# A change to a kernel

A Trainium2 kernel in raw Bass for eight cores. Each change is traced through the code before it is run; then its result is given, and at the end why.

## The inputs

From the reference program:

~~~python
D_MODEL = 1024
BATCH = 16
SEQ = 2048
DEPTH = 1
HEAD_DIM = 64
ATTN_HEADS = 8
ATTN_WIDTH = ATTN_HEADS * HEAD_DIM
ROPE_DIM = HEAD_DIM // 4
ROPE_THETA = 500000.0
DILATED_PATTERNS = ((128, 1), (512, 4), (2048, 16))
HG_HEADS = 4
HG_EXPAND = 128
HG_VDIM = 128
HG_KDIM = HG_HEADS * HG_EXPAND
HG_WIDTH = HG_HEADS * HG_VDIM
HG_CHUNK = 64
MIX_WIDTH = ATTN_WIDTH + HG_WIDTH
IN_SIZES = (ATTN_WIDTH, ATTN_WIDTH, ATTN_WIDTH, HG_KDIM, HG_KDIM, HG_WIDTH, HG_WIDTH)
IN_COLS = sum(IN_SIZES)
D_FF = 2816
EPS = 1e-6
NEG_INF = -1e30
def setup_inputs(seed: int = 0) -> dict:
    key = jax.random.key(seed)
    ks = jax.random.split(key, 20)
    f32 = jnp.float32
    def nrm(k, shape, fan_in):
        return jax.random.normal(k, shape, f32) * (fan_in ** -0.5)
    def gain(k, shape):
        return 1.0 + 0.02 * jax.random.normal(k, shape, f32)
    return {
        'x': jax.random.normal(ks[0], (BATCH, SEQ, D_MODEL), f32),
        'ffn1_norm': gain(ks[1], (DEPTH, D_MODEL)),
        'ffn1_w1': nrm(ks[2], (DEPTH, D_MODEL, D_FF), D_MODEL),
        'ffn1_w3': nrm(ks[3], (DEPTH, D_MODEL, D_FF), D_MODEL),
        'ffn1_w2': nrm(ks[4], (DEPTH, D_FF, D_MODEL), D_FF),
        'mix_norm': gain(ks[5], (DEPTH, D_MODEL)),
        'w_in': nrm(ks[6], (DEPTH, D_MODEL, IN_COLS), D_MODEL),
        'q_norm': gain(ks[7], (DEPTH, HEAD_DIM)),
        'k_norm': gain(ks[8], (DEPTH, HEAD_DIM)),
        'hg_lb_logits': 0.1 * jax.random.normal(ks[9], (DEPTH + 1, HG_KDIM), f32),
        'hg_out_norm': gain(ks[10], (DEPTH, HG_VDIM)),
        'w_out': nrm(ks[11], (DEPTH, MIX_WIDTH, D_MODEL), MIX_WIDTH),
        'ffn2_norm': gain(ks[12], (DEPTH, D_MODEL)),
        'ffn2_w1': nrm(ks[13], (DEPTH, D_MODEL, D_FF), D_MODEL),
        'ffn2_w3': nrm(ks[14], (DEPTH, D_MODEL, D_FF), D_MODEL),
        'ffn2_w2': nrm(ks[15], (DEPTH, D_FF, D_MODEL), D_FF),
    }
~~~

## The kernel

This version passes the check below. Parts that the changes do not touch are left out, as marked.

~~~python
import numpy as np
import ml_dtypes
from collections import deque
from contextlib import ExitStack
import concourse.bass as bass
import concourse.mybir as mybir
from concourse.bass_utils import run_bass_kernel_spmd
F32 = mybir.dt.float32
BF16 = mybir.dt.bfloat16
AF = mybir.ActivationFunctionType
ALU = mybir.AluOpType
AX = mybir.AxisListType
# ... lines 13 to 19 left out
FILL = {"qk": 2, "att": 1, "ig": 0, "hg": 5, "gap": 4}
# ... lines 21 to 26 left out
SEMS = (
# ... lines 28 to 34 left out
    "d_wqkv", "q_mm", "q_va", "q_sq", "q_dv", "q_e", "q_rs", "q_tp", "q_qe", "q_ke", "v_one", "s_v", "d_v1", "d_v2",
    "s_mm", "a_exp", "a_msk", "pv", "o_e", "o_o", "s_den", "d_r8", "o_rc", "s_r8", "d_rb", "o_n0", "o_nm", "s_mx_0", "s_mx_1",
    "d_wi", "d_wg", "ig_mm", "ig_a", "ig_d", "d_wf", "d_wq", "hf_mm", "hq_mm", "h_t", "m_h", "h_af", "h_bt", "h_z", "h_P", "h_S",
    "h_R", "h_kk", "h_kd", "h_qd", "hk_tp", "h_kc", "h_at", "h_am", "h_st", "h_ch", "h_sb", "h_po", "h_sq", "h_e", "h_rs",
    "h_on", "h_ot", "h_oe", "s_ot",
# ... lines 40 to 45 left out
        self.sem = sem
        self.seen = {}
    def wait_ge(self, name, v):
        if v > self.seen.get(name, 0):
            self.e.wait_ge(self.sem[name], v)
            self.seen[name] = v
# ... lines 52 to 80 left out
GROUPS = attention_groups()
NSTEP = len(GROUPS)
NPV = NSTEP - 4
LAST = [max(k for k in range(NSTEP) if GROUPS[k][0] == b) for b in range(4)]
class Plan:
# ... lines 86 to 104 left out
    def group(self, bank=None):
        if bank is None:
            bank = min((b for b in range(3) if self.free_at[b] is not None), key=lambda b: self.free_at[b])
# ... lines 108 to 116 left out
        for p in range(passes):
            for c in range(NFC):
                out.append((kind, c, kind == 0 and s == 0 and p == 0))
    return out
def sequence_2():
    out = []
    for kind, s in ((0, 0), (0, 1), (1, 0), (1, 1)):
        for c in range(4):
            for d in range(8):
                out.append((kind, s, c, d if c % 2 == 0 else 7 - d))
    return out
def loads_2():
    loads, use, last, there, seen = [], [], {}, [], set()
    for g, (kind, s, c, d) in enumerate(GROUP2):
        mine = []
        for half in range(2):
            b = (kind, d, half)
            hit = [n for n in there if loads[n][0] == b]
            if hit:
                n = hit[0]
                there.remove(n)
            else:
                n = len(loads)
                old = there.pop(0) if len(there) == R2 else None
                loads.append((b, kind == 0 and b not in seen, n if old is None else loads[old][2], old))
                seen.add(b)
            there.append(n)
            last[n] = g
            mine.append(n)
        use.append(mine)
    return loads, use, last
SEQ13 = sequence_13()
GROUP2 = sequence_2()
LOAD2, USE2, LAST2 = loads_2()
KIND2 = min(n for n in range(len(LOAD2)) if LOAD2[n][0][0] == 1)
class Walk:
    def __init__(self, C, eng):
        self.C = C
        self.e = eng
        self.q = Queue(eng, C.sem)
        self.pl = Plan()
    def enter(self, conds):
        for name, v in conds:
            self.q.wait_ge(name, v)
    def setup(self): pass
    def tables(self): pass
    def wo_convert(self): pass
    def convert(self, n): pass
    def w13_load(self, n): pass
    def w13_keep(self, n): pass
    def w2_load(self, m): pass
    def w2_keep(self, m): pass
    def h1(self, u, j, bank, need, n, th): pass
    def h3(self, u, b1, j, bank, need, n, c, th): pass
    def xr_load(self, g): pass
    def w2(self, g, bank, need, th, part): pass
    def w2_out(self, g, j, bank): pass
    def x_load(self, it): pass
    def rs_load(self, it): pass
    def square(self, job, k, src, ready, quick, free): pass
    def xo_done(self): pass
    def sums(self, job, j, bank, free): pass
    def spread(self, job): pass
    def rs_store(self, job): pass
    def scale(self, it): pass
    def wqkv_load(self, s, a): pass
    def v_ones(self, s): pass
    def qkv(self, s, a, dt): pass
    def qk_dve(self, s, a, dt): pass
    def qk_turn(self, s, a, dt, free): pass
    def v_store(self, s, a): pass
    def v_load(self, s, a): pass
# ... lines 189 to 194 stand in the diff
    def chunk_mul(self, s, a, b): pass
    def ig_load(self, s, i): pass
    def ig(self, s, tt): pass
    def wf_load(self, s, h): pass
    def wq_load(self, s, h): pass
    def hg_init(self, s): pass
    def hg_f(self, s, b): pass
    def hg_gates(self, s, b): pass
    def hg_q(self, s, b): pass
    def hg_keys(self, s, b): pass
    def hg_kt(self, s, b): pass
    def hg_att(self, s, b): pass
    def hg_state(self, s, b): pass
    def hg_chain(self, s, b): pass
    def hg_po(self, s, b): pass
# ... lines 210 to 215 stand in the diff
    def wo(self, s, c, d): pass
    def finish(self): pass
def new_job(E, acc):
    E.pl.jobs += 1
    E.pl.acc_of[E.pl.jobs - 1] = acc
    return E.pl.jobs - 1
def squares(E, job, k, src, ready):
    pl = E.pl
    acc = pl.acc_of[job]
    free = None
    if k == 0:
        old = pl.last_on.get(acc)
        if old is not None:
            for f in list(pl.fins):
                if f[1] == old:
                    finish(E, f)
            free = pl.fin_mm[old]
        pl.last_on[acc] = job
    quick = ready is None and src["first"] is not None
    E.square(job, k, src, ready, quick, free)
    pl.sq += 1
    if k > 0 and quick:
        pl.ad0 += 1
    elif k > 0:
        pl.ad += 1
    pl.acc[job] = ("n_a0", pl.ad0) if quick else ("n_ad", pl.ad)
def finish(E, f):
    pl = E.pl
    pl.fins.remove(f)
    finish_sum(E, f[1])
    if f[2] is not None:
        push_scale(E, *f[2])
def finish_sum(E, job):
    pl = E.pl
    k = pl.complete()
    pl.fin_at[job] = pl.fin
    if pl.own_bank:
        E.sums(job, k, 3, pl.b3)
        pl.ev += 1
        pl.b3 = [("f_ev", pl.ev)]
    else:
        bank, need = pl.group()
        E.sums(job, k, bank, [("f_ev", need)])
        pl.ev += 1
        pl.free_at[bank] = pl.ev
    pl.fin += 1
    pl.fin_mm[job] = k + 1
    if job >= 2:
        pl.stores.append([3, job])
def push_squares(E, c, job, first=None):
    for k in range(8):
        E.pl.items.append({"what": "sq", "x": "x", "c": c, "k": k, "job": job, "first": None if first is None else 8 * first + k})
    if first is not None:
        E.pl.items.append({"what": "fin", "job": job})
def push_scale(E, src, c, job, gain, kind, at, waits=(), first=None):
    pl = E.pl
    n = pl.bc
    pl.bc += 1
    for k in range(8):
        pl.items.append({"what": "sc", "x": src, "c": c, "k": k, "job": job, "gain": gain, "dst": (kind, at), "n": n, "waits": waits,
                         "first": None if first is None else 8 * first + k})
def tick(E, force=False):
    pl = E.pl
    pl.ticks += 1
    if pl.items:
        it = pl.items[0]
        ready = it["what"] == "fin" or it["first"] is not None or ("i" in it and (force or pl.ticks >= it["asked"] + RXT))
        if ready:
            pl.items.popleft()
            if it["what"] == "fin":
                finish_sum(E, it["job"])
                E.spread(it["job"])
            elif it["what"] == "sq":
                squares(E, it["job"], it["k"], it, None)
                if it["first"] is None:
# ... lines 291 to 294 left out
            else:
                E.scale(it)
                pl.sc += 1
                if it["first"] is None:
# ... lines 299 to 307 left out
    for it in pl.items:
        if it["what"] == "fin" or pl.held == RXT:
            break
        if it["first"] is None and "i" not in it:
# ... lines 312 to 320 left out
def sums_due(E, step=1):
# ... lines 322 to 342 left out
def w2_ahead(E, upto=len(LOAD2)):
    pl = E.pl
    while pl.l2 < min(upto, pl.w2_lim) and (LOAD2[pl.l2][3] is None or LOAD2[pl.l2][3] in pl.free2):
# ... lines 346 to 435 left out
                E.w2_out(g, done, bank)
                pl.ev += 1
                pl.free_at[bank] = pl.ev
                _, _, c, d = GROUP2[g]
                pl.xs[4 * s + c, d] = ("s_xr_%d" % (g % RX), 16 * (g // RX + 1))
                if kind == 0:
                    squares(E, job, k, E.C.xr[g % RX], ("f_ev", pl.ev))
                    pl.xr_sq[g] = pl.sq
                if g + 2 < g_end:
                    E.xr_load(g + 2)
                if k == 7 and kind == 0:
                    pl.fins.append([3, job, ("xs", c, job, 1, "hTm", c) if s == 0 and c >= 2 else None])
                    pl.sjob[4 * s + c] = job
                yield
def fill(E, n):
    pl = E.pl
    for _ in range(n):
        if pl.stream is None:
            return
        try:
            next(pl.stream)
        except StopIteration:
            pl.stream = None
            return
        pl.pieces += 1
        pl.left -= 1
        if pl.converting and pl.pieces % 3 == 0 and pl.nconv < NFC + 16:
            E.convert(pl.nconv)
            pl.nconv += 1
        sums_due(E)
        if pl.pieces % 2 == 0 or len(pl.items) > 2:
            tick(E)
def fill_all(E):
    while E.pl.stream is not None:
        fill(E, 1)
def chain_step(E):
    pl = E.pl
    for item in list(pl.chain):
        age, s, a, b = item
        if age == 2:
            E.chunk_r8(s, a, b)
        elif age == 4:
            E.chunk_rc(s, a, b)
        elif age == 5:
            E.chunk_rb(s, a, b)
        elif age == 7:
            E.chunk_mul(s, a, b)
            pl.chain.remove(item)
            continue
        item[0] += 1
def mixing(E, s):
    pl = E.pl
    for a in range(4):
        for dt in range(9):
            if dt < 8:
                while dt // 2 + 4 * s not in pl.hTm:
                    if (pl.fins or pl.stores) and pl.stream is not None:
                        fill(E, 1)
                    else:
                        sums_due(E)
                    tick(E, True)
                E.qkv(s, a, dt)
            fill(E, 1 if FILL["qk"] else 0)
            if dt < 8:
                E.qk_dve(s, a, dt)
            fill(E, FILL["qk"] - 1 if FILL["qk"] else 0)
            if dt >= 1:
                E.qk_turn(s, a, dt - 1, pl.b3)
                pl.b3 = [("q_ke", (s * 4 + a) * 8 + dt)]
            chain_step(E)
        E.v_store(s, a)
        if a < 3:
# ... lines 508 to 513 stand in the diff
            if k == 4:
# ... lines 515 to 527 stand in the diff
    fill(E, FILL["gap"])
    E.enter([("o_nm", 16 * (s + 1)), ("pv", 4 * NPV * (s + 1)), ("s_mx_0", 16 * 8 * (s + 1)), ("s_mx_1", 16 * 8 * (s + 1))])
    E.enter(pl.b3)
    pl.own_bank = False
    E.wf_load(s, 0)
    E.wq_load(s, 0)
    for tt in range(16):
        E.ig(s, tt)
        fill(E, FILL["ig"])
    E.enter([("ig_a", 32 * (s + 1)), ("ig_d", 16 * (s + 1))])
    E.hg_init(s)
    E.hg_f(s, 0)
    fill(E, 1)
    E.hg_gates(s, 0)
    E.hg_q(s, 0)
    fill(E, 1)
    E.hg_keys(s, 0)
    E.hg_kt(s, 0)
    fill(E, 1)
    n = FILL["hg"]
    pl.converting = s == 0
    for b in range(17):
        if b < 16:
            E.hg_att(s, b)
            E.hg_state(s, b)
        if b < 15:
            E.hg_f(s, b + 1)
            if b in (2, 6, 10):
                E.wf_load(s, b // 4 + 1)
        if b >= 1:
            E.hg_on(s, b - 1)
        if b == 15:
            E.wo_load(s, 1)
        fill(E, n - 5 if n else 0)
        if b < 16:
            E.hg_chain(s, b)
        if b == 15:
            E.mt_load(s, 1)
        fill(E, 1 if n else 0)
        if b >= 1:
            E.hg_ot(s, b - 1)
# ... lines 569 to 574 stand in the diff
                E.wq_load(s, b // 4 + 1)
        if b < 16:
            E.hg_po(s, b)
        if b < 15:
            E.hg_keys(s, b + 1)
        if b < 16:
            E.hg_sq(s, b)
        if b == 15:
            for i in range(4):
                E.xo_load(32 * s + i)
        fill(E, 2 if n else 0)
        if b < 15:
            E.hg_kt(s, b + 1)
        if b == 14:
            E.wo_load(s, 0)
            E.mt_load(s, 0)
        fill(E, 1 if n else 0)
    pl.converting = False
    while pl.left > 24:
        fill(E, 1)
    w13_ahead(E, pl.lag13 + R13)
    pl.own_bank, pl.b3 = True, [("h_oe", 16 * (s + 1))]
    for i in range(4, 6):
        E.xo_load(32 * s + i)
    if s == 0:
        push_scale(E, "xs", 4, pl.sjob[4], 1, "hTm", 4, [("hf_mm", 16), ("hq_mm", 16)])
    job = None
    for i in range(32):
        x, c, d = 32 * s + i, i // 8, i % 8
        if d == 0:
            job = new_job(E, 1 + c % 2)
        E.wo(s, c, d)
        pl.xs[4 * s + c, d] = ("s_xo_%d" % (x % RXO), 16 * (x // RXO + 1))
        squares(E, job, d, E.C.xo[x % RXO], ("wo_ev", x + 1))
        pl.xo_sq[x] = pl.sq
        if d == 7 and c + 2 < 4:
            E.mt_load(s, c + 2)
        if i + 6 < 32:
            E.xo_load(x + 6)
        if d == 7:
            pl.wjob[4 * s + c] = job
            pl.fins.append([4, job, ("xs", 4 * s + c, job, 2, "hT", c, [("f_mm", pl.mm)]) if c < (1 if s == 0 else 2) else None])
        if s == 0 and i == 24:
            push_scale(E, "xs", 5, pl.sjob[5], 1, "hTm", 5, [("wo_mm", 24)])
        if pl.stream is not None:
            fill(E, 1)
        else:
            sums_due(E)
        tick(E)
    fill_all(E)
    if s == 0:
        push_scale(E, "xs", 6, pl.sjob[6], 1, "hTm", 6, [("wo_mm", 32)])
        push_scale(E, "xs", 7, pl.sjob[7], 1, "hTm", 7,
                   [("wo_ev", 32), ("n_sq", pl.sq)] + [("s_xo_%d" % k, 64) for k in range(RXO)])
    else:
        E.xo_done()
def program(E):
    pl = E.pl
    pl.xjob, pl.sjob, pl.wjob, pl.xr_sq, pl.xo_sq = {}, {}, {}, {}, {}
    E.setup()
    w13_ahead(E, R13 - 1)
    for c in range(2):
        pl.xjob[c] = new_job(E, c)
        push_squares(E, c, pl.xjob[c], c)
        push_scale(E, "x", c, pl.xjob[c], 0, "hT", c, (), c)
    def next_first(kind, s, nh, nxt):
        def after(p):
            free = [("f_mm", pl.mm)]
            if (p + 1) * nh < 4:
                for i in range(nh):
                    c = 4 * s + (p + 1) * nh + i
                    push_scale(E, "x" if kind == 0 else "xs", c, pl.xjob[c] if kind == 0 else pl.wjob[c], 0 if kind == 0 else 2, "hT", i, free)
            elif nxt is not None:
# ... lines 648 to 658 left out
    fill(E, 7)
# ... lines 660 to 665 left out
class Tensor(Walk):
    def h1(self, u, j, bank, need, n, th):
        C, q, e = self.C, self.q, self.e
# ... lines 669 to 675 left out
        C, q, e = self.C, self.q, self.e
# ... lines 677 to 681 left out
        C, q, e = self.C, self.q, self.e
# ... lines 683 to 690 left out
        C, q, e = self.C, self.q, self.e
# ... lines 692 to 699 left out
        C, q, e = self.C, self.q, self.e
# ... lines 701 to 703 left out
    def qkv(self, s, a, dt):
        C, q, e = self.C, self.q, self.e
        N = (s * 4 + a) * 8 + dt
        q.wait_ge("d_wqkv", 16 * (s * 4 + a + 1))
        if dt < 2:
            q.wait_ge("a_exp", 2 * NSTEP * (s * 4 + a))
            q.wait_ge("o_e", 4 * (s * 4 + a))
            q.wait_ge("o_o", 4 * (s * 4 + a))
# ... lines 712 to 721 left out
        C, q, e = self.C, self.q, self.e
# ... lines 723 to 730 left out
    def scores(self, s, a, k):
        C, q, e = self.C, self.q, self.e
        P = s * 4 + a
# ... lines 734 to 745 left out
    def values(self, s, a, k):
        if k < 4:
            return
        C, q, e = self.C, self.q, self.e
        P = s * 4 + a
        b, tiles, pvs, m = GROUPS[k]
        V = P * NPV + k - 4
        q.wait_ge("o_e", 4 * P + b)
        q.wait_ge("o_o", 4 * P + b)
        q.wait_ge("d_v1" if pvs[0][0] == 1 else "q_va", 16 * (P + 1) if pvs[0][0] == 1 else 8 * (P + 1))
        q.wait_ge("a_msk", 2 * (NSTEP * P + k) + 2)
        for n, (ten, tile, c0, w, cols, first) in enumerate(pvs):
            for h in range(2):
                ins = e.matmul(C.ps[:, 6 + h, cols], lhsT=C.Vaug[ten][:, tile, 64 * h:64 * h + 128], rhs=C.pt[h][V % 3][:, c0:c0 + w],
                               start=first, stop=False, skip_group_check=True)
        if k in LAST:
            q.wait_ge("d_v2", 16 * (P + 1))
            for r in range(16):
                for h in range(2):
                    ins = e.matmul(C.ps[:, 6 + h, r:r + 497:16], lhsT=C.Vaug[2][:, r, 64 * h:64 * h + 128],
# ... lines 766 to 768 left out
        C, q, e = self.C, self.q, self.e
# ... lines 770 to 782 left out
    def hg_f(self, s, b):
        C, q, e = self.C, self.q, self.e
        B, h = 16 * s + b, b // 4
        q.wait_ge("d_wf", 16 * (4 * s + h + 1))
        q.wait_ge("h_kc", B)
        if b >= 3:
            q.wait_ge("h_oe", B - 2)
# ... lines 790 to 794 left out
        C, q, e = self.C, self.q, self.e
        B, h = 16 * s + b, b // 4
# ... lines 797 to 802 left out
    def hg_kt(self, s, b):
        C, q, e = self.C, self.q, self.e
        B = 16 * s + b
        q.wait_ge("h_kk", B + 1)
        if b >= 2:
            q.wait_ge("h_oe", B - 1)
# ... lines 809 to 812 left out
        C, q, e = self.C, self.q, self.e
        B = 16 * s + b
# ... lines 815 to 820 left out
        C, q, e = self.C, self.q, self.e
        B, h = 16 * s + b, b // 4
# ... lines 823 to 830 left out
        C, q, e = self.C, self.q, self.e
        B, h = 16 * s + b, b // 4
# ... lines 833 to 847 left out
    def hg_ot(self, s, b):
        C, q, e = self.C, self.q, self.e
        B = 16 * s + b
        q.wait_ge("h_on", 4 * (B + 1))
        q.wait_ge("h_t", min(B + 3, 16 * (s + 1)))
        q.wait_ge("h_kc", min(B + 2, 16 * (s + 1)))
        for i in range(4):
            ins = e.transpose(out=C.psb[3][:, i, :], in_=C.on[:, i, :], identity=C.ident)
        ins.then_inc(C.sem["h_ot"], 1)
    def wo(self, s, c, d):
        C, q, e = self.C, self.q, self.e
# ... lines 859 to 862 left out
        q.wait_ge("h_oe", 16 * (s + 1))
# ... lines 864 to 867 left out
        ins.then_inc(C.sem["wo_mm"], 1)
class Scalar(Walk):
    def tables(self):
        C, q, e = self.C, self.q, self.e
        q.wait_ge("c_v", 1)
        e.activation(out=C.lbt[:, 0:4], in_=C.lbt[:, 0:4], func=AF.Tanh, scale=0.5).then_inc(C.sem["c_a"], 1)
    def h1(self, u, j, bank, need, n, th):
        C, q, e = self.C, self.q, self.e
        q.wait_ge("f_ev", self.pl.tu.get(u - 2, 0))
        q.wait_ge("f_mm", j + 1)
        e.activation(out=C.ft[u % 2][:, :], in_=C.ps[:, bank, :], func=AF.Tanh, scale=0.5).then_inc(C.sem["f_tanh"], 1)
    def square(self, job, k, src, ready, quick, free):
        C, q, e, pl = self.C, self.q, self.e, self.pl
        if ready is None:
            q.wait_ge(*C.x_there(src))
            src = C.x_tile(src)
        else:
            q.wait_ge(*ready)
        if k == 0:
            dst = C.acc[pl.acc_of[job]]
            if free is not None:
                q.wait_ge("f_mm", free)
        elif quick:
            dst = C.sqb[pl.ad0 % 2]
            q.wait_ge("n_a0", pl.ad0 - 1)
        else:
            dst = C.sqb[pl.ad % 2]
            q.wait_ge("n_a0", pl.ad0)
            q.wait_ge("n_ad", pl.ad - 1)
        e.activation(out=dst[:, :], in_=src[:, :], func=AF.Square, scale=1.0 / 32.0).then_inc(C.sem["n_sq"], 1)
    def qkv(self, s, a, dt):
        C, q, e = self.C, self.q, self.e
        P = s * 4 + a
        N = P * 8 + dt
        q.wait_ge("v_one", s + 1)
        q.wait_ge("pv", NPV * P)
        q.wait_ge("d_v2", 16 * P)
        q.wait_ge("d_v1", 16 * P)
        q.wait_ge("q_mm", 2 * N + 2)
        b0 = 4 + 2 * (dt % 2)
        e.copy(out=C.Vaug[0].rearrange("p t (k d) -> p t k d", d=64)[:, 2 * dt:2 * dt + 2, 0:3:2, :],
               in_=C.ps[:, b0:b0 + 2, 256:384].rearrange("p t (k d) -> p t k d", d=64)).then_inc(C.sem["q_va"], 1)
        q.wait_ge("q_dv", 7 * (N - 1) + 1)
        e.activation(out=C.sq[:, :, :], in_=C.ps[:, b0:b0 + 2, 0:256], func=AF.Square, scale=0.125).then_inc(C.sem["q_sq"], 1)
    def qk_turn(self, s, a, dt, free):
        C, q, e = self.C, self.q, self.e
        P = s * 4 + a
        N = P * 8 + dt
        q.wait_ge("c_v", 6)
        q.wait_ge("s_mm", 2 * NSTEP * P)
        q.wait_ge("q_tp", N + 1)
        e.activation(out=C.qT[:, dt * 256:(dt + 1) * 256].rearrange("p (a b) -> p a b", b=128), in_=C.psb[3][:, 0:2, :], func=AF.Identity,
                     scale=C.gqk[:, 0:1]).then_inc(C.sem["q_qe"], 1)
        e.copy(out=C.kT[:, dt * 256:(dt + 1) * 256].rearrange("p (a b) -> p a b", b=128), in_=C.psb[3][:, 2:4, :]).then_inc(C.sem["q_ke"], 1)
    def scores(self, s, a, k):
        C, q, e = self.C, self.q, self.e
        P = s * 4 + a
        K = NSTEP * P + k
        w = sum(t[4] for t in GROUPS[k][1])
        for h in range(2):
            q.wait_ge("s_mm", 2 * K + 1 + h)
            if k < 4:
                q.wait_ge("pv", NPV * P)
                dst = C.P3[:, h, 4 * k:4 * k + 4, :].rearrange("p r t -> p (r t)")
            else:
                V = P * NPV + k - 4
                q.wait_ge("pv", V - 2)
                dst = C.pt[h][V % 3][:, 0:w]
            e.activation(out=dst, in_=C.ps[:, 4 + h, 0:w], func=AF.Exp, scale=0.125).then_inc(C.sem["a_exp"], 1)
    def chunk_out(self, s, a, b):
        C, q, e = self.C, self.q, self.e
        P = s * 4 + a
        X = 4 * P + b
# ... lines 941 to 946 stand in the diff
        q.wait_ge("ig_mm", m + 1)
        e.copy(out=C.vtm[:, tt, :], in_=C.ps[:, 3 + (2 * tt) % 5, :]).then_inc(C.sem["ig_a"], 1)
        q.wait_ge("ig_mm", m + 2)
        q.wait_ge("ig_d", 16 * s + tt - 1)
        e.activation(out=C.tg[tt % 2][:, :], in_=C.ps[:, 3 + (2 * tt + 1) % 5, :], func=AF.Tanh, scale=0.5).then_inc(C.sem["ig_a"], 1)
    def hg_f(self, s, b):
        C, q, e = self.C, self.q, self.e
        B = 16 * s + b
        q.wait_ge("hf_mm", B + 1)
        q.wait_ge("h_kk", B)
        e.activation(out=C.t[:, :], in_=C.ps[:, 3, :], func=AF.Tanh, scale=0.5).then_inc(C.sem["h_t"], 1)
    def hg_kt(self, s, b):
        C, q, e = self.C, self.q, self.e
        B = 16 * s + b
        q.wait_ge("hk_tp", B + 1)
        q.wait_ge("h_st", 8 * (B - 1))
        e.copy(out=C.kktm[b % 2][:, :, :], in_=C.psb[3][:, 0:4, :]).then_inc(C.sem["h_kc"], 1)
    def hg_chain(self, s, b):
        C, q, e = self.C, self.q, self.e
        B = 16 * s + b
        q.wait_ge("h_ch", 8 * (B + 1))
        q.wait_ge("h_po", B)
        e.copy(out=C.Sbf[b % 2][:, :, :], in_=C.Sf[:, 1:9, :]).then_inc(C.sem["h_sb"], 1)
    def hg_sq(self, s, b):
        C, q, e = self.C, self.q, self.e
        B = 16 * s + b
        q.wait_ge("h_po", B + 1)
        q.wait_ge("h_rs", B - 1)
        q.wait_ge("h_sq", 4 * B)
        for i in range(4):
            e.activation(out=C.junk[:, i * 128:(i + 1) * 128], in_=C.ps[:, 7, i * 128:(i + 1) * 128], func=AF.Square, scale=2.0 / 128.0 ** 0.5,
                         accum_out=C.ss4[b % 2][:, i:i + 1]).then_inc(C.sem["h_sq"], 1)
    def hg_ot(self, s, b):
        C, q, e = self.C, self.q, self.e
        B = 16 * s + b
        q.wait_ge("h_ot", B + 1)
# ... lines 983 to 988 stand in the diff
        q.wait_ge("d_cf", 16)
        q.wait_ge("d_cg", 16)
        e.tensor_tensor(out=C.lbt[:, 0:4], in0=C.cf[:, LBL:LBL + 4], in1=C.cf[:, LBL + 4:LBL + 8], op=ALU.subtract).then_inc(C.sem["c_v"], 1)
        g16 = C.cf[:, G16:G16 + 64].unsqueeze(1).to_broadcast([128, 16, 64])
        for at in (COS, SIN):
            tab = C.cf[:, at:at + 1024].rearrange("p (t g) -> p t g", g=64)
            e.tensor_tensor(out=tab, in0=tab, in1=g16, op=ALU.mult).then_inc(C.sem["c_v"], 1)
        e.tensor_tensor(out=C.gqk[:, 0:1], in0=C.cf[:, GQ:GQ + 1], in1=C.cf[:, GK:GK + 1], op=ALU.mult).then_inc(C.sem["c_v"], 1)
        q.wait_ge("c_a", 1)
        e.tensor_scalar(out=C.lbt[:, 4:8], in0=C.lbt[:, 0:4], scalar1=0.25, scalar2=0.75, op0=ALU.mult, op1=ALU.add).then_inc(C.sem["c_v"], 1)
        e.tensor_scalar(out=C.lbt[:, 8:12], in0=C.lbt[:, 0:4], scalar1=-0.25, scalar2=0.25, op0=ALU.mult, op1=ALU.add).then_inc(C.sem["c_v"], 1)
        e.tensor_scalar(out=C.lbt[:, 12:16], in0=C.lbt[:, 0:4], scalar1=0.25, scalar2=-0.25, op0=ALU.mult, op1=ALU.add).then_inc(C.sem["c_v"], 1)
    def h3(self, u, b1, j, bank, need, n, c, th):
        C, q, e, pl = self.C, self.q, self.e, self.pl
        q.wait_ge("f_tanh", u + 1)
        q.wait_ge("f_mm", j + 1)
        e.scalar_tensor_tensor(out=C.ft[u % 2][:, :], in0=C.ft[u % 2][:, :], scalar=1.0, in1=C.ps[:, bank, :], op0=ALU.add,
                               op1=ALU.mult).then_inc(C.sem["f_ev"], 1)
        q.wait_ge("f_ev", pl.ev + 1)
        e.tensor_tensor(out=C.gT[th][:, c, :], in0=C.ft[u % 2][:, :], in1=C.ps[:, b1, :], op=ALU.mult).then_inc(C.sem["f_ev"], 1)
    def w2_out(self, g, j, bank):
        C, q, e = self.C, self.q, self.e
        q.wait_ge("f_mm", j + 1)
        xr = C.xr[g % RX][:, :]
        if g < 16:
            q.wait_ge("s_xr_%d" % (g % RX), 16 * (g // RX))
            q.wait_ge("n_sq", self.pl.xr_sq.get(g - RX, 0))
            x = C.x0[8 * GROUP2[g][2] + GROUP2[g][3]][:, :]
        else:
            q.wait_ge(*C.loadxr[g])
            x = xr
        e.scalar_tensor_tensor(out=xr, in0=C.ps[:, bank, :], scalar=0.25, in1=x, op0=ALU.mult, op1=ALU.add).then_inc(C.sem["f_ev"], 1)
    def sums(self, job, j, bank, free):
        C, q, e = self.C, self.q, self.e
        q.wait_ge("f_mm", j + 1)
        n = self.pl.fin_at[job]
        if n >= 2:
            q.wait_ge("n_dg", 2)
            q.wait_ge("s_rs_%d" % (n % 2), 16 * (n // 2 - 1))
        e.tensor_scalar(out=C.rv[n % 2][:, :], in0=C.ps[:, bank, 0:4], scalar1=EPS, scalar2=None, op0=ALU.add).then_inc(C.sem["f_ev"], 1)
    def square(self, job, k, src, ready, quick, free):
        if not quick or k == 0:
            return
        C, q, e, pl = self.C, self.q, self.e, self.pl
        q.wait_ge("n_sq", pl.sq + 1)
        q.wait_ge("n_a0", pl.ad0)
        acc = C.acc[pl.acc_of[job]][:, :]
        e.tensor_tensor(out=acc, in0=acc, in1=C.sqb[pl.ad0 % 2][:, :], op=ALU.add).then_inc(C.sem["n_a0"], 1)
    def spread(self, job):
        C, q, e = self.C, self.q, self.e
        q.wait_ge("d_cb", 16)
        q.wait_ge("n_rs", job + 1)
        q.wait_ge("n_bc", job)
        e.tensor_tensor(out=C.rsb[0].rearrange("p (a b) -> p a b", b=128), in0=C.ident.unsqueeze(1).to_broadcast([128, 4, 128]),
                        in1=C.rv[job].unsqueeze(2).to_broadcast([128, 4, 128]), op=ALU.mult).then_inc(C.sem["n_dg"], 1)
    def xo_done(self):
        for k in range(RXO):
            self.q.wait_ge("s_xo_%d" % k, 128)
        self.q.wait_ge("n_sq", self.pl.sq)
    def scale(self, it):
        C, q, e = self.C, self.q, self.e
        kind, at = it["dst"]
        for name, v in it["waits"]:
            q.wait_ge(name, v)
        q.wait_ge("d_cf", 16)
        if it["first"] is None:
            q.wait_ge("d_rs_%d" % (it["n"] % 2), 16 * (it["n"] // 2))
            rs = C.rsb[it["n"] % 2][:, :]
        else:
            q.wait_ge("n_bc", it["job"] + 1)
            rs = C.ps[:, 4 + it["job"], :]
        q.wait_ge(*C.x_there(it))
# ... lines 1061 to 1065 left out
    def v_ones(self, s):
        C, q, e = self.C, self.q, self.e
        e.memset(C.Vaug[0][:, :, 64:128], 1.0).then_inc(C.sem["v_one"], 1)
    def qk_dve(self, s, a, dt):
        C, q, e = self.C, self.q, self.e
# ... lines 1071 to 1075 left out
        e.tensor_reduce(out=C.ss8[N % 2][:, :], in_=C.sq.rearrange("p t (g d) -> p (t g) d", d=64), axis=AX.X, op=ALU.add).then_inc(C.sem["q_dv"], 1)
# ... lines 1077 to 1090 left out
    def scores(self, s, a, k):
        C, q, e = self.C, self.q, self.e
        P = s * 4 + a
# ... lines 1094 to 1107 left out
    def chunk_out(self, s, a, b):
        C, q, e = self.C, self.q, self.e
        P = s * 4 + a
        X = 4 * P + b
        q.wait_ge("pv", NPV * P + LAST[b] - 3)
        q.wait_ge("o_nm", X - 1)
        e.tensor_copy(out=C.EO[X % 2][:, 1, :], in_=C.ps[:, 7, :]).then_inc(C.sem["o_o"], 1)
    def chunk_rc(self, s, a, b):
        C, q, e = self.C, self.q, self.e
        X = 4 * (4 * s + a) + b
        q.wait_ge("d_r8", 16 * (X + 1))
        e.reciprocal(out=C.r8[:, :, :], in_=C.r8[:, :, :]).then_inc(C.sem["o_rc"], 1)
    def ig(self, s, tt):
        C, q, e = self.C, self.q, self.e
# ... lines 1122 to 1125 left out
        C, q, e = self.C, self.q, self.e
# ... lines 1127 to 1132 left out
        C, q, e = self.C, self.q, self.e
        B, h = 16 * s + b, b // 4
# ... lines 1135 to 1148 left out
        C, q, e = self.C, self.q, self.e
        B, h = 16 * s + b, b // 4
# ... lines 1151 to 1166 left out
        C, q, e = self.C, self.q, self.e
        B = 16 * s + b
# ... lines 1169 to 1173 left out
        C, q, e = self.C, self.q, self.e
        B = 16 * s + b
# ... lines 1176 to 1186 left out
        C, q, e = self.C, self.q, self.e
        B, h = 16 * s + b, b // 4
# ... lines 1189 to 1194 left out
        C, q, e = self.C, self.q, self.e
# ... lines 1196 to 1200 left out
class Gpsimd(Walk):
    last = ("c_p", 3)
    def setup(self):
        C, q, e = self.C, self.q, self.e
# ... lines 1205 to 1212 left out
        C, q, e = self.C, self.q, self.e
# ... lines 1214 to 1220 left out
    def w2_load(self, m):
# ... lines 1222 to 1224 left out
        C, q, e = self.C, self.q, self.e
        if old is not None:
# ... lines 1227 to 1231 left out
        C, q, e, pl = self.C, self.q, self.e, self.pl
# ... lines 1233 to 1240 left out
        C, q, e = self.C, self.q, self.e
# ... lines 1242 to 1247 left out
    def wqkv_load(self, s, a):
        C, q, e = self.C, self.q, self.e
        P = 4 * s + a
# ... lines 1251 to 1255 left out
        C, q, e = self.C, self.q, self.e
# ... lines 1257 to 1264 left out
    def chunk_mul(self, s, a, b):
        C, q, e = self.C, self.q, self.e
        X = 4 * (4 * s + a) + b
        q.wait_ge("d_rb", 32 * (X + 1))
        q.wait_ge("s_mx_%d" % (X % 2), 16 * (X // 2))
        q.wait_ge(*self.last)
        e.tensor_tensor(out=C.nrm[X % 2][0:64, :], in0=C.EO[X % 2][0:64, 0, :], in1=C.Rb[0:64, :], op=ALU.mult).then_inc(C.sem["o_n0"], 1)
        q.wait_ge("o_n0", X + 1)
        e.tensor_tensor(out=C.nrm[X % 2][64:128, :], in0=C.EO[X % 2][64:128, 1, :], in1=C.Rb[64:128, :], op=ALU.mult).then_inc(C.sem["o_nm"], 1)
        self.last = ("o_nm", X + 1)
    def ig_load(self, s, i):
        C, q, e = self.C, self.q, self.e
# ... lines 1277 to 1283 left out
        C, q, e = self.C, self.q, self.e
# ... lines 1285 to 1287 left out
        C, q, e = self.C, self.q, self.e
# ... lines 1289 to 1291 left out
        C, q, e = self.C, self.q, self.e
        B = 16 * s + b
# ... lines 1294 to 1301 left out
        C, e = self.C, self.e
# ... lines 1303 to 1305 left out
        C, e = self.C, self.e
# ... lines 1307 to 1311 left out
class Sync(Walk):
    def setup(self):
        C, e = self.C, self.e
# ... lines 1315 to 1321 left out
        C, e = self.C, self.e
        e.dma_start(out=C.cf[:, COS:NCF], in_=C.cf_d[:, COS:NCF]).then_inc(C.sem["d_cg"], 16)
    def w13_load(self, n):
        kind, c, first = SEQ13[n]
        if first:
            return
        C, q, e = self.C, self.q, self.e
        if kind == 0:
            n0 = self.pl.st13[(kind, c)]
            q.wait_ge("s_w13_%d" % (n0 % R13), C.keep13[n0])
        else:
            q.wait_ge("c_b", 16 * (NFC + 16))
        q.wait_ge("f_mm", self.pl.free13[n - R13])
        if SEQ13[n - R13][2]:
            q.wait_ge("s_w13_%d" % (n % R13), C.keep13[n - R13])
        e.dma_start(out=C.w13[n % R13][:, :, :, :], in_=C.w13_b[kind][c]).then_inc(C.sem["d_w13_%d" % (n % R13)], 16)
    def w13_keep(self, n):
        C, q, e = self.C, self.q, self.e
        kind, c, first = SEQ13[n]
        q.wait_ge(*C.load13[n])
        e.dma_start(out=C.w13_b[kind][c], in_=C.w13[n % R13][:, :, :, :]).then_inc(C.sem["s_w13_%d" % (n % R13)], 16)
    def w2_load(self, m):
        (kind, d, half), first, slot, old = LOAD2[m]
        if first:
            return
        C, q, e = self.C, self.q, self.e
        if kind == 0:
            m0 = self.pl.st2[kind, d, half]
            q.wait_ge("s_w2_%d" % LOAD2[m0][2], C.keep2[m0])
        else:
            q.wait_ge("c_b", 16 * (NFC + 16))
        q.wait_ge(*self.pl.free2[old])
        if LOAD2[old][1]:
            q.wait_ge("s_w2_%d" % slot, C.keep2[old])
        e.dma_start(out=C.w2s[slot][:, :, :], in_=C.w2_b[kind][d, half]).then_inc(C.sem["d_w2_%d" % slot], 16)
    def w2_keep(self, m):
        C, q, e = self.C, self.q, self.e
        (kind, d, half), first, slot, old = LOAD2[m]
        q.wait_ge(*C.load2[m])
        e.dma_start(out=C.w2_b[kind][d, half], in_=C.w2s[slot][:, :, :]).then_inc(C.sem["s_w2_%d" % slot], 16)
    def xr_load(self, g):
        C, q, e, pl = self.C, self.q, self.e, self.pl
        kind, s, c, d = GROUP2[g]
        if g < 16:
            return
        q.wait_ge("s_xr_%d" % (g % RX), 16 * (g // RX))
        q.wait_ge("n_sq", pl.xr_sq.get(g - RX, 0))
        if kind == 1:
            q.wait_ge(*pl.xs[4 * s + c, d])
        v = C.x_v if kind == 0 else C.xs_v
        e.dma_start(out=C.xr[g % RX][:, :], in_=v[4 * s + c, d]).then_inc(C.sem["d_xr_%d" % (g % RX)], 16)
    def w2_out(self, g, j, bank):
        C, q, e = self.C, self.q, self.e
        kind, s, c, d = GROUP2[g]
        q.wait_ge("f_ev", self.pl.ev + 1)
        v = C.out_v if kind == 1 else C.xs_v
        e.dma_start(out=v[4 * s + c, d], in_=C.xr[g % RX][:, :]).then_inc(C.sem["s_xr_%d" % (g % RX)], 16)
    def x_load(self, it):
        C, q, e = self.C, self.q, self.e
        i = it["i"]
        if i >= RXT:
            q.wait_ge(*self.pl.x_free[i - RXT])
        if it["x"] == "xs":
            q.wait_ge(*self.pl.xs[it["c"], it["k"]])
        v = C.x_v if it["x"] == "x" else C.xs_v
        e.dma_start(out=C.xt[i % RXT][:, :], in_=v[it["c"], it["k"]]).then_inc(C.sem["d_xt_%d" % (i % RXT)], 16)
    def rs_store(self, job):
        C, q, e = self.C, self.q, self.e
        n = self.pl.fin_at[job]
        q.wait_ge("n_rs", n + 1)
        e.dma_start(out=C.rsd[job:job + 1, :].rearrange("o (p c) -> p (o c)", c=4), in_=C.rv[n % 2][:, :]).then_inc(C.sem["s_rs_%d" % (n % 2)], 16)
    def rs_load(self, it):
        C, q, e, pl = self.C, self.q, self.e, self.pl
        n, at = it["n"], pl.fin_at[it["job"]]
        q.wait_ge("s_rs_%d" % (at % 2), 16 * (at // 2))
# ... lines 1397 to 1409 stand in the diff
        q.wait_ge("s_v", 16 * (P + 1))
        q.wait_ge("pv", NPV * P)
# ... lines 1412 to 1424 stand in the diff
        q.wait_ge("s_den", 32 * (X + 1))
        q.wait_ge("s_r8", 16 * X)
        e.dma_start(out=C.r8[:, :, :], in_=C.den[X % 2].rearrange("h (p a) -> p h a", a=4)).then_inc(C.sem["d_r8"], 16)
    def chunk_rc(self, s, a, b):
        C, q, e = self.C, self.q, self.e
        X = 4 * (4 * s + a) + b
        q.wait_ge("o_rc", X + 1)
        e.dma_start(out=C.rden[X % 2].rearrange("h (p a) -> p h a", a=4), in_=C.r8[:, :, :]).then_inc(C.sem["s_r8"], 16)
    def chunk_rb(self, s, a, b):
        C, q, e = self.C, self.q, self.e
        X = 4 * (4 * s + a) + b
        q.wait_ge("s_r8", 16 * (X + 1))
        q.wait_ge("o_nm", X)
        for h in range(2):
            e.dma_start(out=C.Rb[64 * h:64 * h + 64, :], in_=C.rden[X % 2][h:h + 1, :].to_broadcast([64, 512])).then_inc(C.sem["d_rb"], 16)
    def chunk_mul(self, s, a, b):
        C, q, e = self.C, self.q, self.e
# ... lines 1442 to 1452 stand in the diff
        q.wait_ge("h_qd", 16 * (s + 1))
        q.wait_ge("hk_tp", 16 * (s + 1))
        q.wait_ge("h_st", 8 * (16 * s + 15))
        q.wait_ge("h_po", 16 * s + 15)
        e.dma_start(out=C.wo[dh][:, :, :], in_=C.wout_b[dh]).then_inc(C.sem["d_wo_%d" % dh], 16)
    def mt_load(self, s, c):
        C, q, e = self.C, self.q, self.e
        n = 4 * s + c
        q.wait_ge("hf_mm", 16 * (s + 1))
        q.wait_ge("hq_mm", 16 * (s + 1))
        q.wait_ge("s_mx_0", 128 * (s + 1))
        q.wait_ge("s_mx_1", 128 * (s + 1))
        q.wait_ge("s_ot", 16 * (16 * s + 13 + c))
        if c >= 2:
            q.wait_ge("wo_mm", 32 * s + 8 * (c - 1))
        e.dma_start(out=C.mt[n % 2][:, :, :], in_=C.mixed[s, c]).then_inc(
            C.sem["d_mt_%d" % (n % 2)], 16)
    def xo_load(self, x):
        C, q, e = self.C, self.q, self.e
        s, c, d = x // 32, x // 8, x % 8
        if x % RXO < 4:
            q.wait_ge("hf_mm", 16 * (s + 1))
            q.wait_ge("hq_mm", 16 * (s + 1))
        else:
            q.wait_ge("h_oe", 16 * (s + 1))
        q.wait_ge("s_xo_%d" % (x % RXO), 16 * (x // RXO))
        q.wait_ge("n_sq", self.pl.xo_sq.get(x - RXO, 0))
        q.wait_ge(*self.pl.xs[c, d])
        e.dma_start(out=C.xo[x % RXO][:, :], in_=C.xs_v[c, d]).then_inc(C.sem["d_xo_%d" % (x % RXO)], 16)
    def wo(self, s, c, d):
        C, q, e = self.C, self.q, self.e
        x = 32 * s + 8 * c + d
        q.wait_ge("wo_ev", x + 1)
        e.dma_start(out=C.xs_v[4 * s + c, d], in_=C.xo[x % RXO][:, :]).then_inc(C.sem["s_xo_%d" % (x % RXO)], 16)
    def finish(self):
        q = self.q
        G = self.pl.g
        for k in range(RX):
            q.wait_ge("s_xr_%d" % k, 16 * len(range(k, G, RX)))
def counts(names):
    count, out = {}, {}
    for n, name in enumerate(names):
        if name is not None:
            count[name] = count.get(name, 0) + 16
            out[n] = (name, count[name])
    return out
def build():
    nc = bass.Bass("TRN2", target_bir_lowering=False)
    def din(name, shape, dt=F32):
        return nc.dram_tensor(name, shape, dt, kind="ExternalInput").ap()
    def scratch(name, shape, dt):
        return nc.dram_tensor(name, shape, dt, kind="Internal").ap()
    C = Store()
    C.x_v = din("x", [8, 8, 128, 512])
    C.out_v = nc.dram_tensor("out", [8, 8, 128, 512], F32, kind="ExternalOutput").ap()
    C.w13_d = [din("w13_%d" % i, [NFC, 128, 2, 8, 128]) for i in range(2)]
    C.w2_d = [din("w2_%d" % i, [8, 2, 128, 11, 128]) for i in range(2)]
    C.wqkv_d = din("wqkv", [4, 128, 8, 384])
    C.wi_d = din("wi", [128, 8, 512])
    C.wg_d = din("wg", [128, 8, 512])
    C.wfq_d = din("wfq", [4, 2, 128, 8, 128])
    C.wout_d = din("wout", [128, 8, 1024])
    C.cf_d = din("cf", [128, NCF])
    C.cb_d = din("cb", [128, NCB], BF16)
    C.xs_v = scratch("xs", [8, 8, 128, 512], F32)
    C.rsd = scratch("rsd", [24, 512], F32)
    C.w13_b = [scratch("w13b_%d" % i, [NFC, 128, 2, 8, 128], BF16) for i in range(2)]
    C.w2_b = [scratch("w2b_%d" % i, [8, 2, 128, 11, 128], BF16) for i in range(2)]
    C.wout_b = scratch("woutb", [2, 128, 8, 512], BF16)
    C.vsc = scratch("vsc", [S, 192], BF16)
    C.mixed = scratch("mixed", [2, 4, 128, 8, 512], BF16)
    den, rden = scratch("den", [2, 2, 512], F32), scratch("rden", [2, 2, 512], F32)
    C.den, C.rden = [den[i] for i in range(2)], [rden[i] for i in range(2)]
    C.keep13 = {n: v for n, (_, v) in counts(["s%d" % (n % R13) if first else None for n, (_, _, first) in enumerate(SEQ13)]).items()}
    C.keep2 = {n: v for n, (_, v) in counts(["s%d" % slot if first else None for _, first, slot, _ in LOAD2]).items()}
    C.load13 = counts([("c_w13_%d" if first else "d_w13_%d") % (n % R13) for n, (_, _, first) in enumerate(SEQ13)])
    C.loadxr = counts([None if g < 16 else "d_xr_%d" % (g % RX) for g in range(len(GROUP2))])
    C.load2 = counts([("c_w2_%d" if first else "d_w2_%d") % slot for _, first, slot, _ in LOAD2])
    with ExitStack() as st:
        sb = lambda name, shape, dt: st.enter_context(nc.sbuf_tensor(name, shape, dt))
        C.cf = sb("cf_sb", [128, NCF], F32)
        C.cb = sb("cb_sb", [128, NCB], BF16)
        small = sb("small", [128, 34], F32)
        C.mh, C.rv, C.ones = small[:, 0:8], [small[:, 8 + 4 * i:12 + 4 * i] for i in range(2)], small[:, 16:17]
        C.gqk, C.lbt = small[:, 17:18], small[:, 18:34]
        C.acc = [sb("acc%d" % i, [128, 512], F32) for i in range(3)]
        C.sqb = [sb("sqb%d" % i, [128, 512], F32) for i in range(2)]
        C.rsb = [sb("rsb%d" % i, [128, 512], F32) for i in range(2)]
        C.w13 = [sb("w13s%d" % i, [128, 2, 8, 128], BF16) for i in range(R13)]
        C.w2s = [sb("w2s%d" % i, [128, 11, 128], BF16) for i in range(R2)]
        hT0 = sb("hT0", [128, 8, 512], BF16)
        gT0 = sb("gT0", [128, NFC, 512], BF16)
        C.xr = [sb("xr%d" % i, [128, 512], F32) for i in range(RX)]
        C.ft = [sb("ft%d" % i, [128, 512], F32) for i in range(2)]
        C.xt = [sb("xt%d" % i, [128, 512], F32) for i in range(RXT)]
        hTm = sb("hTm", [128, 4 * 8 * 512], BF16)
        C.hTm = hTm.rearrange("p (c k t) -> p c k t", k=8, t=512)
        stage = sb("stage", [128, STAGE // 2], BF16)
        C.ps = st.enter_context(nc.psum_tensor("ps", [128, 8, 512], F32))
        C.psb = [C.ps[:, i, :].bitcast(BF16).rearrange("p (k t) -> p k t", t=128) for i in range(8)]
        C.sem = {n: st.enter_context(nc.semaphore(n)) for n in SEMS}
# ... lines 1554 to 1567 left out
        C.hT, C.gT = [hT0, hT1], [gT0, gT1]
        C.x0 = [carve(7168 + i * 2048, [128, 512], F32)[0] for i in range(16)]
        C.x_tile = lambda it: C.xt[it["i"] % RXT] if it["first"] is None else C.x0[it["first"]]
        C.x_there = lambda it: (("d_xt_%d" % (it["i"] % RXT), 16 * (it["i"] // RXT + 1)) if it["first"] is None
                                else ("d_x1", 128) if it["first"] >= 8 else ("d_x0" if it["first"] < 4 else "d_x2", 64))
        C.wqkv, o = carve(0, [128, 8, 384], BF16)
        C.sq, o = carve(o, [128, 2, 256], F32)
        C.rA, o = carve(o, [128, 8, 16], F32)
        C.rB, o = carve(o, [128, 8, 16], F32)
        C.r16, o = carve(o, [128, 8, 16], F32)
        C.rA, C.rB, C.r16 = [v.rearrange("p (t g) d -> p t g d", g=4) for v in (C.rA, C.rB, C.r16)]
        C.qr = [None, None]
        C.ss8, C.rs8 = [None, None], [None, None]
# ... lines 1581 to 1586 left out
        C.Vaug = [None] * 3
        for i in range(3):
            C.Vaug[i], o = carve(o, [128, 16, 192], BF16)
        C.qT, o = carve(o, [128, 2048], BF16)
        C.kT, o = carve(o, [128, 2048], BF16)
        C.P3, o = carve(o, [128, 2, 16 * 128], BF16)
        C.P3 = C.P3.rearrange("p h (r t) -> p h r t", t=128)
        C.pt = [[None] * 3, [None] * 3]
# ... lines 1595 to 1597 left out
        C.EO = [None, None]
        for i in range(2):
            C.EO[i], o = carve(o, [128, 2, 512], F32)
        C.Rb, o = carve(o, [128, 512], F32)
        C.nrm = [None, None]
        for i in range(2):
            C.nrm[i], o = carve(o, [128, 512], BF16)
        C.r8, o = carve(o, [128, 2, 4], F32)
        C.wi, o = carve(0, [128, 8, 512], BF16)
        C.wg, o = carve(o, [128, 8, 512], BF16)
        C.t, o = carve(0, [128, 512], F32)
        C.A, o = carve(o, [128, 513], F32)
        C.Suf, o = carve(o, [128, 513], F32)
        C.en, o = carve(o, [128, 513], F32)
        C.bt, o = carve(o, [128, 512], F32)
        C.kk, o = carve(o, [128, 512], BF16)
        C.kktm, C.qd, C.Sbf, C.attm, C.ss4, C.rs4 = [[None, None] for _ in range(6)]
        C.kktm[0], o = carve(o, [128, 4, 128], BF16)
# ... lines 1616 to 1631 left out
        C.oT, o = carve(o, [128, 512], BF16)
# ... lines 1633 to 1730 left out
~~~

## The check

Each version is built for the chip and then run in the instruction-level simulator with its race detector on. The run must end, and the outputs must be finite and agree with the reference within bounds. A version can fail by a data race, a semaphore race, a deadlock, NaN or inf, wrong values, a read of memory that it has not written, or a refusal by the build. The simulator fills memory that was never written with NaN and refuses most reads of bytes that still belong to an earlier tile.

## Change 1, to the kernel above

~~~diff
--- before.py
+++ after.py
@@ -189,6 +189,7 @@
     def scores(self, s, a, k): pass
     def values(self, s, a, k): pass
     def chunk_out(self, s, a, b): pass
+    def den_store(self, s, a, b): pass
     def chunk_r8(self, s, a, b): pass
     def chunk_rc(self, s, a, b): pass
     def chunk_rb(self, s, a, b): pass
@@ -210,6 +211,7 @@
     def hg_sq(self, s, b): pass
     def hg_on(self, s, b): pass
     def hg_ot(self, s, b): pass
+    def ot_store(self, s, b): pass
     def wo_load(self, s, dh): pass
     def mt_load(self, s, c): pass
     def xo_load(self, x): pass
@@ -508,6 +510,7 @@
             E.wqkv_load(s, a + 1)
         if s == 1 and a == 0:
             E.enter([("n_sq", pl.sq)] + [("s_xo_%d" % k, 64) for k in range(RXO)])
+        late = None
         for k in range(NSTEP + 1):
             if k < NSTEP:
                 E.scores(s, a, k)
@@ -515,13 +518,19 @@
                 E.v_load(s, a)
             if a == 3 and k in (6, 12):
                 E.ig_load(s, k // 6 - 1)
-            fill(E, FILL["att"])
+            fill(E, 1)
+            if late is not None:
+                E.den_store(*late)
+                late = None
+            fill(E, FILL["att"] - 1)
             chain_step(E)
             if k >= 1:
                 E.values(s, a, k - 1)
                 if k - 1 in LAST:
                     E.chunk_out(s, a, LAST.index(k - 1))
+                    late = (s, a, LAST.index(k - 1))
                     pl.chain.append([1, s, a, LAST.index(k - 1)])
+    E.den_store(*late)
     while pl.chain:
         fill(E, 1)
         chain_step(E)
@@ -569,6 +578,8 @@
         if b < 15:
             E.hg_gates(s, b + 1)
         fill(E, 1 if n else 0)
+        if b >= 1:
+            E.ot_store(s, b - 1)
         if b < 15:
             E.hg_q(s, b + 1)
             if b in (2, 6, 10):
@@ -941,6 +952,14 @@
         q.wait_ge("pv", NPV * P + LAST[b] - 3)
         q.wait_ge("o_nm", X - 1)
         e.copy(out=C.EO[X % 2][:, 0, :], in_=C.ps[:, 6, :]).then_inc(C.sem["o_e"], 1)
+    def den_store(self, s, a, b):
+        C, q, e = self.C, self.q, self.e
+        X = 4 * (4 * s + a) + b
+        q.wait_ge("d_r8", 16 * X)
+        q.wait_ge("o_e", X + 1)
+        e.dma_start(out=C.den[X % 2][0:1, :], in_=C.EO[X % 2][64:65, 0, :]).then_inc(C.sem["s_den"], 16)
+        q.wait_ge("o_o", X + 1)
+        e.dma_start(out=C.den[X % 2][1:2, :], in_=C.EO[X % 2][0:1, 1, :]).then_inc(C.sem["s_den"], 16)
     def ig(self, s, tt):
         C, q, e = self.C, self.q, self.e
         m = 32 * s + 2 * tt
@@ -983,6 +1002,18 @@
         q.wait_ge("s_ot", 16 * B)
         e.activation(out=C.oT[:, :].rearrange("p (a b) -> p a b", b=128), in_=C.psb[3][:, 0:4, :], func=AF.Identity,
                      scale=C.gout[:, 0:1]).then_inc(C.sem["h_oe"], 1)
+    def ot_store(self, s, b):
+        C, q, e = self.C, self.q, self.e
+        B = 16 * s + b
+        q.wait_ge("h_oe", B + 1)
+        e.dma_start(out=C.mixed[s, b % 4][:, 4 + b // 4, :], in_=C.oT[:, :]).then_inc(C.sem["s_ot"], 16)
+    def v_store(self, s, a):
+        C, q, e = self.C, self.q, self.e
+        P = 4 * s + a
+        q.wait_ge("q_va", 8 * (P + 1))
+        q.wait_ge("d_v1", 16 * P)
+        q.wait_ge("d_v2", 16 * P)
+        e.dma_start(out=C.vsc.rearrange("(t p) c -> p t c", p=128), in_=C.Vaug[0][:, :, :]).then_inc(C.sem["s_v"], 16)
 class Vector(Walk):
     def tables(self):
         C, q, e = self.C, self.q, self.e
@@ -1397,13 +1428,6 @@
         q.wait_ge("n_bc", 2)
         q.wait_ge("n_sc", pl.b_free[n - 2])
         e.dma_start(out=C.rsb[n % 2][:, :], in_=C.rsd[it["job"]:it["job"] + 1, :].to_broadcast([128, 512])).then_inc(C.sem["d_rs_%d" % (n % 2)], 16)
-    def v_store(self, s, a):
-        C, q, e = self.C, self.q, self.e
-        P = 4 * s + a
-        q.wait_ge("q_va", 8 * (P + 1))
-        q.wait_ge("d_v1", 16 * P)
-        q.wait_ge("d_v2", 16 * P)
-        e.dma_start(out=C.vsc.rearrange("(t p) c -> p t c", p=128), in_=C.Vaug[0][:, :, :]).then_inc(C.sem["s_v"], 16)
     def v_load(self, s, a):
         C, q, e = self.C, self.q, self.e
         P = 4 * s + a
@@ -1412,13 +1436,6 @@
         e.dma_start(out=C.Vaug[1].rearrange("p (j r) c -> p j (r c)", r=4),
                     in_=C.vsc.rearrange("(j p r) c -> p j (r c)", p=128, r=4)).then_inc(C.sem["d_v1"], 16)
         e.dma_start(out=C.Vaug[2].rearrange("p r c -> p (r c)"), in_=C.vsc.rearrange("(p r) c -> p (r c)", r=16)).then_inc(C.sem["d_v2"], 16)
-    def chunk_out(self, s, a, b):
-        C, q, e = self.C, self.q, self.e
-        X = 4 * (4 * s + a) + b
-        q.wait_ge("o_e", X + 1)
-        e.dma_start(out=C.den[X % 2][0:1, :], in_=C.EO[X % 2][64:65, 0, :]).then_inc(C.sem["s_den"], 16)
-        q.wait_ge("o_o", X + 1)
-        e.dma_start(out=C.den[X % 2][1:2, :], in_=C.EO[X % 2][0:1, 1, :]).then_inc(C.sem["s_den"], 16)
     def chunk_r8(self, s, a, b):
         C, q, e = self.C, self.q, self.e
         X = 4 * (4 * s + a) + b
@@ -1442,11 +1459,6 @@
         X = 4 * (4 * s + a) + b
         q.wait_ge("o_nm", X + 1)
         e.dma_start(out=C.mixed[s, b][:, a, :], in_=C.nrm[X % 2][:, :]).then_inc(C.sem["s_mx_%d" % (X % 2)], 16)
-    def hg_ot(self, s, b):
-        C, q, e = self.C, self.q, self.e
-        B = 16 * s + b
-        q.wait_ge("h_oe", B + 1)
-        e.dma_start(out=C.mixed[s, b % 4][:, 4 + b // 4, :], in_=C.oT[:, :]).then_inc(C.sem["s_ot"], 16)
     def wo_load(self, s, dh):
         C, q, e = self.C, self.q, self.e
         q.wait_ge("c_wo", 32)
~~~

### Trace

1. The hunks in order.
   - `Walk` gains empty stubs `den_store` and `ot_store`.
   - `mixing` sets `late = None` per pass, splits `fill(E, FILL["att"])` into `fill(E, 1)` and `fill(E, FILL["att"] - 1)`, calls `den_store` one step after `chunk_out`, and calls it once more after the loop.
   - The `hg` loop calls `ot_store(s, b - 1)` after a fill.
   - `Scalar` gains `den_store` (`EO` to `den`, `s_den`, new wait on `d_r8`), `ot_store` (`oT` to `mixed`, `s_ot`) and `v_store` (`Vaug[0]` to `vsc`, `s_v`).
   - `Sync` loses `v_store`, `chunk_out` and `hg_ot`.

2. Legality and dispatch. The three stores keep their access patterns and only change issuer. SBUF to DRAM from the Activation queue is HWDGE, the same kind as from SP in the Trainium skill's page "DMA: Bandwidth & Descriptors". No cast or accumulate is involved. `Scalar.v_store` overrides an existing stub, and the two new names have stubs for the other engines. No SBUF is added.

3. Fill counts. `FILL["att"]` is 1, so the calls are `fill(E, 1)` and `fill(E, 0)`; `range(0)` does nothing. Pieces per step are unchanged.

4. Is `late` ever lost, or None at the end? It is set at step k where `k - 1 in LAST`, stored and cleared at k+1 before any new assignment. The last trip has k = NSTEP and group NSTEP-1. `chunk_out` waits for `NPV * P + LAST[b] - 3` groups, and with LAST[3] = NSTEP-1 that is NPV(P+1), the whole pass. The body of `attention_groups` is left out, so that the final group belongs to chunk 3 is consistent with these counts and not printed. Given it, `late` is (s, a, 3) after the loop.

5. `den_store`, chunk X = 0: `d_r8` ≥ 0 is skipped, `o_e` ≥ 1 and `o_o` ≥ 1 are waited for, then two DMAs bring `s_den` to 32. If `chunk_out` falls at step k0, the store is at k0+1. The chain item is appended with age 1, becomes 2 at k0+1, and `chunk_r8` is issued at k0+2, waiting for `s_den` ≥ 32. The producer is ahead of its consumer in the walk.

6. Can the new `d_r8` wait form a cycle? For X the wait is 16·X, so the load of X-1 must have landed. That load is on Sync at k0+2 of chunk X-1 and needs `s_den` ≥ 32X, from the store of X-1, and `s_r8` ≥ 16(X-1), from X-2's `chunk_rc`. The old Sync `chunk_out` sat behind `o_e`, which needs `o_nm` ≥ X-1, which needs `chunk_rb(X-2)` on that same Sync queue at that chunk's k0+5. For the old code to run, two chunk gaps had to span at least 5 steps.

7. That bounds pairs, not each single gap. With a gap of 2 or more, X's store at k0+3 or later follows X-1's load in the walk. With a gap of 1 the store precedes the load, at step k0+2, but `chain_step` comes at once. The later Scalar work is not what `chunk_r8` waits for: its two semaphores come from the earlier store and the earlier `chunk_rc`. For X = 3 the post-loop store likewise needs only 48 on `d_r8`. For X = 16, the drained chain of the first sequence has already given 256.

8. Does `den[X % 2]` or `s_den` race? The earlier reader of that slot is the load of X-2, finished at `d_r8` ≥ 16(X-1); the wait asks for 16X. As for the semaphore, could X's increments fill the wait of X-1 at 32X? They are issued only after the load of X-1 completed, which lies beyond that wait. The page's warning about two in-flight DMAs sharing a semaphore applies to the pair inside one X, and the reader waits for the pair's full 32.

9. `EO` reuse. `chunk_out(X + 2)` waits `o_nm` ≥ X+1. That multiply follows `d_rb`, `s_r8`, `o_rc`, `d_r8` and finally `s_den` ≥ 32(X+1), so both reads of `EO[X % 2]` have landed before it is overwritten. The writes are complete before the reads because `o_o` is waited for, and `o_e` too, although Scalar itself wrote half 0.

10. `v_store`, P = 0: `q_va` ≥ 8 covers all eight copies. Columns 64:128 of `Vaug[0]` come from the Vector memset; Scalar waited `v_one` ≥ s+1 in `qkv`. For P = 1, `d_v1` ≥ 16 and `d_v2` ≥ 16 show that the loads from `vsc` ended. The next overwrite of `Vaug[0]` in `qkv` waits the same two at 16(P+1), and those loads followed `s_v` ≥ 16(P+1). The store's own read is therefore done, and a later `s_v` increment cannot meet an older wait.

11. `ot_store`. At b = 1 it sends block 0 after `h_oe` ≥ 1. At b = 2 the Scalar `hg_ot` for block 1 waits `s_ot` ≥ 16 before overwriting `oT`; the store was issued one trip earlier on the same queue, so no self-block. At b = 16 block 15 goes out, and for s = 1 the first `hg_ot` wait is 256, all met by sequence 0. The stores are serialised, so `s_ot` grows by whole 16s.

12. Consumers in `mt_load`: c = 0 at b = 14 asks for 13 stores, the 13th (block 12) issued at b = 13. c = 1 at b = 15 asks for 14, block 13 issued at b = 14. c = 2 and 3 ask for 15 and 16, all issued before the `wo` loop. Sync does not block ahead of an unissued store.

13. Waits Sync loses: `q_va`, `o_e`, `o_o`, `h_oe`. Does a later Sync write lean on them? `v_load` and `chunk_r8` regain them through `s_v` and `s_den`; `chunk_rb` through `s_r8`. `xo_load` with slot ≥ 4 waits `h_oe` ≥ 16(s+1) by name, and `Queue.seen` now simply emits it.

14. The remaining leaners are `wo_load`, `mt_load` and the first four `xo_load`s. The carve lines for `mt`, `xo` and `wo` are left out. The waits on `hf_mm` and `hq_mm`, and the `hTm` scales held for `wo_mm` and `wo_ev`, fit `mt` and early `xo` lying in `hTm`, whose block readers those waits cover. `wo_load` names `h_qd`, `hk_tp`, `h_st` and `h_po`. `h_oe` up to 14 held for `wo_load(s, 1)` before, which does not cover the last work on blocks 14 and 15, so the named waits had to carry those buffers already.

15. Weighing. The riskiest new access is the `den` store, now detached from Sync's queue order; `q.wait_ge("d_r8", 16 * X)` closes both the slot and the semaphore. `oT` is closed by `s_ot`, and `vsc` by `d_v1` and `d_v2`. What stays open is only the unprinted overlays of step 14. The forecast is that the version passes.

Verdict before the run: it passes the check (chance of passing: 89 in 100).

### Result

The version deadlocked.

~~~text
DeadlockException: Deadlock detected!
simulate(): machine quiescent with 5 timeline(s) still parked — deadlock:
  Core 0: DVE waits for SP, SP waits for ACT, ACT waits for DVE.
  Core 0: DVE is stuck at I-22303 (EventSemaphore, just before kernel.py:1150): d_r8 (Sem182) is 48 and must be >= 64. SP I-29211 (DMACopy, kernel.py:1444) would add 16, but comes 1 instruction after I-29210, where SP is stuck; 28 more instructions would add to it.
  Core 0: SP is stuck at I-29210 (EventSemaphore, just before kernel.py:1444): s_den (Sem181) is 96 and must be >= 128. ACT I-18252 (DMACopy, kernel.py:960) would add 16, but comes 86 instructions after I-18166, where ACT is stuck; 45 more instructions would add to it.
  Core 0: ACT is stuck at I-18166 (EventSemaphore, just before kernel.py:922): q_dv (Sem165) is 84 and must be >= 85. DVE I-22308 (TensorReduce, kernel.py:1107) would add 1, but comes 5 instructions after I-22303, where DVE is stuck; 363 more instructions would add to it.
  Core 0: PL is stuck at I-27541 (EventSemaphore, just before kernel.py:1292): q_dv (Sem165) is 84 and must be >= 85. DVE I-22308 (TensorReduce, kernel.py:1107) would add 1, but comes 5 instructions after I-22303, where DVE is stuck; 363 more instructions would add to it.
  Core 0: PE is stuck at I-3694 (EventSemaphore, just before kernel.py:740): q_dv (Sem165) is 84 and must be >= 91. DVE I-22308 (TensorReduce, kernel.py:1107) would add 1, but comes 5 instructions after I-22303, where DVE is stuck; 363 more instructions would add to it.
~~~

## Trying a fix

DVE, SP and ACT wait in a ring. DVE stands in `chunk_rc` for X = 3 (`d_r8` 48 of 64), SP in `chunk_r8` for X = 3 (`s_den` 96 of 128), and ACT in `qkv` for P = 1, dt = 5 (`q_dv` 84 of 85). Three chunks give 3 * 32 = 96, so both stores of X = 3 are missing; ACT's next store belongs to pass 1. The added `E.den_store(*late)` after the steps has four spaces: it runs once after all four passes, while `late = None` at the next pass drops chunk 3 of passes 0 to 2. The chain item survives and asks for that store. The flush has to run once per pass, before `late` is reset, so it belongs inside `for a`. `ot_store` reaches every block.

~~~diff
--- before.py
+++ after.py
@@ -531,5 +531,5 @@
                     late = (s, a, LAST.index(k - 1))
                     pl.chain.append([1, s, a, LAST.index(k - 1)])
-    E.den_store(*late)
+        E.den_store(*late)
     while pl.chain:
         fill(E, 1)
~~~

Every pass now issues four pairs, so X = 3 brings `s_den` to 128 before pass 1 starts, and the sequence ends at 16 pairs. The flush waits only for `d_r8` of the previous chunk and for copies already issued. The risk is a short gap between the last two chunks, which would put that load behind later fill work on SP, and overlays in left-out lines that the first deadlock hid. Both look unlikely. Chance of passing: 88 in 100.

The patched version passed the check.

The run confirms that the flush inside `for a` ends the deadlock and that the simulator finds no race or wrong value behind it; the patched version was not run on a chip. The patch cures the fault: the missing stores are issued, no wait is added or loosened, and every moved store stays on ACT. Neither a short gap nor a hidden overlay caused a failure in this run.

## Why change 1 failed

The deciding rule is the code's: a count waited for must have its increments issued, so every item put on `pl.chain` needs its own pair of stores. In the kernel before the change, Sync's `chunk_out` stored at once inside the k loop, so no store could be carried over a pass boundary and lost there. By the code's waits a chip would hang as well (not run).

The trace in hindsight. Step 4 went wrong: it asked whether `late` is "ever lost, or None at the end" and closed with "`late` is (s, a, 3) after the loop". It took "the loop" to be the k loop and never asked which loop the call follows. Its "stored and cleared at k+1 before any new assignment" is false for a chunk set at k = NSTEP: that loop has no step k+1, and in passes 0 to 2 the next assignment is `late = None`. Step 7 repeats this with "For X = 3 the post-loop store likewise needs only 48 on `d_r8`"; in the failing version X = 3 has no store. Step 1's "once more after the loop" hid the same ambiguity.

The indentation is printed: `        late = None` against `    E.den_store(*late)`, level with `while pl.chain:`. Running a = 0 and then a = 1 by hand would have shown `late` reset while the chain item of X = 3 lives on. Step 5 ran only X = 0.

Step 6 also went wrong: it takes `s_den` ≥ 32X "from the store of X-1" as given, but for X = 4 the store of X-1 = 3 does not exist, so the new `d_r8` wait for X = 4 can never be met. Step 7's 256 for X = 16 rests on the same assumption. Steps 8 and 9 are right that the waits keep the slots and `EO` from being overwritten too early, but a wait does not show that its count arrives. Step 15's "What stays open is only the unprinted overlays" was therefore false, and so was its forecast.

Step 13's list leaves out `d_v1` and `d_v2`, which Sync loses with `v_store`; `v_load` regains them through `s_v`, so this does not bear on the failure.

To carry over. When a change defers an action to a later trip and flushes it after a loop, check by indentation which loop the flush follows, and run the last trip of the first outer pass into the second, counting the semaphore its consumer waits for.
